# Transformer block with attention, spatial gating and a squared-ReLU feed-forward network

A Trainium2 kernel in Tile, and a series of changes to it. Each change is traced through the code, then its result is given.

The kernel runs projection units on the PE, feeding attention, a spatial gating branch and output projections, then a feed-forward network of two products, each built from the seven block products P1 to P7. The fp32 operands of the projections and of both products are split into a high and a low `F32R` part, and three matmuls per block accumulate in PSUM banks of `ps_mm` and `ps_ax`. ScalarE and VectorE split operands and evacuate banks, and with GpSimd they compute norms, while DMAs load weights and pass sums, factors and the residual through DRAM tiles. Small generators in `tasks`, advanced by `tick`, interleave their instructions with the main loops; the PE is under `manual_schedule`, so its instructions keep the order of the code. Tile orders all other accesses by their dependencies and hands out slots per tag: eight `s8` slots each in `sr_pool` and `sl_pool`, and two in `sx_pool`.

## The inputs

The reference program's inputs, by name, type and shape:

~~~text
x: float32 [1, 512, 2048]
norm_mix_g: float32 [1, 2048]
w_in: float32 [1, 2048, 5128]
b_f: float32 [1, 8]
gmlp_ln_g: float32 [1, 1024]
gmlp_ln_b: float32 [1, 1024]
w_s: float32 [1, 8, 128, 128]
b_s: float32 [1, 8, 128]
attn_out_g: float32 [1, 1024]
gmlp_out_g: float32 [1, 1024]
w_out: float32 [1, 2048, 2048]
norm_ffn_g: float32 [1, 2048]
w_ff1: float32 [1, 2048, 8192]
w_ff2: float32 [1, 8192, 2048]
norm_final_g: float32 [2048]
~~~

## The kernel

This version passes the check below. Parts that the changes do not touch are left out, as marked.

~~~python
import math
from contextlib import ExitStack
import concourse.bass as bass
from concourse import mybir
from concourse.masks import make_identity
from concourse._compat import with_exitstack
F32 = mybir.dt.float32
F32R = mybir.dt.float32r
BF16 = mybir.dt.bfloat16
AF = mybir.ActivationFunctionType
ALU = mybir.AluOpType
AX = mybir.AxisListType
PE = mybir.EngineType.PE
P = 128
D = 2048
S = 512
NT = S // P
KT = D // P
DA = 1024
H = 8
DFF = 8192
NU = DFF // 512
EPS = 1e-6
GELU_C = math.sqrt(2.0 / math.pi)
GELU_B = 0.044715
MASKED = -1.0e30
G_MIX, G_OUT, G_FFN, B_S, B_F, G_LAST = 0, 16, 32, 48, 56, 57
AHEAD = 3
@with_exitstack
def hybrid_block(ctx, tc, xT, win, wf_in, wout, w1, w2, cols_in, ln_in, ws_in, out):
    nc = tc.nc
    const = ctx.enter_context(tc.tile_pool(name="const", bufs=1))
    sm = ctx.enter_context(tc.tile_pool(name="sm", bufs=4))
    raw_pool = ctx.enter_context(tc.tile_pool(name="raw_pool", bufs=4))
    dram = ctx.enter_context(tc.tile_pool(name="dram", bufs=1, space=bass.MemoryType.DRAM))
    left_stack, right_stack = ExitStack(), ExitStack()
    def pool(name, bufs, side, stack=ctx):
        return stack.enter_context(tc.tile_pool(name=name, bufs=bufs, side=side, reuse_waits="tile"))
# ... lines 39 to 44 left out
    ps_mm = ctx.enter_context(tc.tile_pool(name="ps_mm", bufs=6, space=bass.MemoryType.PSUM))
    ps_ax = ctx.enter_context(tc.tile_pool(name="ps_ax", bufs=1, space=bass.MemoryType.PSUM))
    ctx.enter_context(tc.manual_schedule(engines={PE}))
    def s8(name, dtype=F32, where=None):
        return (where or sr_pool).tile([P, 4, 512], dtype, tag="s8", name=name)
    def t2(name, dtype=F32):
        return t2_pool.tile([P, 512], dtype, tag="t2", name=name)
    def mm(name):
        return ps_mm.tile([P, 512], F32, tag="mm", name=name)
    def ax(name, which=0):
        return ps_ax.tile([P, 512], F32, tag=f"ax{which}", name=name)
    def f(ap):
        return ap.bitcast(F32)
    warm = t2("warm").bitcast(BF16)[:, 0:512]
    nc.vector.memset(warm, 0.0)
    nc.scalar.copy(sm.tile([P, 1], F32, tag="rs", name="act_warm"), warm[:, 0:1])
    ident = const.tile([P, P], F32, name="ident")
    make_identity(nc, ident)
    ones_r = const.tile([P, P], F32R, name="ones_r")
    nc.gpsimd.memset(f(ones_r), 1.0)
    neg_half = const.tile([P, 1], F32, name="neg_half")
    nc.gpsimd.memset(neg_half, -0.5)
    one_col = const.tile([P, 1], F32, name="one_col")
    nc.gpsimd.memset(one_col, 1.0)
    mask = const.tile([P, P], F32, name="mask")
# ... lines 70 to 72 left out
    cols = const.tile([P, 73], F32, name="cols")
    pwarm = ax("pwarm")
    for _ in range(12):
        nc.tensor.matmul(pwarm, lhsT=warm[:, 0:P], rhs=warm, start=True, stop=True)
    xh4, xl4 = ([s8(f"{n}{c}", F32R, sl_pool) for c in range(4)] for n in ("xh", "xl"))
    xh, xl = ([x4[k // 4][:, k % 4, :] for k in range(KT)] for x4 in (xh4, xl4))
    ss1 = const.tile([P, 512], F32, tag="ssum", name="ss1")
    xr = [s8(f"xr{c}") for c in range(4)]
    nc.scalar.dma_start(out=cols, in_=cols_in)
    def load_x(k, n, eng=None):
        (eng or nc.sync).dma_start(out=xr[k // 4][:, k % 4:k % 4 + n, :], in_=xT[k:k + n].rearrange("k p c -> p k c"))
    def split_x(k):
        t = xr[k // 4][:, k % 4, :]
        nc.scalar.copy(xh[k], t)
        nc.vector.tensor_tensor(xl[k], t, f(xh[k]), ALU.subtract)
    def square_x(k):
        t = xr[k // 4][:, k % 4, :]
        if k == 0:
            nc.scalar.activation(ss1, t, AF.Square)
        else:
            nc.scalar.activation(t, t, AF.Square)
            nc.gpsimd.tensor_tensor(ss1, ss1, t, ALU.add)
    def inv_root(dst, src, n, m, eps=EPS):
        nc.vector.tensor_scalar(dst, src, 1.0 / n, eps, ALU.mult, ALU.add)
        nc.gpsimd.tensor_tensor(dst, dst, neg_half[:, 0:1].broadcast_to([P, m]), ALU.pow)
    def sum_inv_root(r, ss, n, name, bank=None):
        pr = bank or ax(f"pr_{name}", 1)
        for tb in range(NT):
            nc.tensor.matmul(pr[:, tb:tb + 1], lhsT=ss[:, tb * P:(tb + 1) * P], rhs=one_col,
                             start=True, stop=True)
        inv_root(r, pr[:, 0:NT], n, NT)
    def spread_parts(r, name):
        dg, dh, dl = t2(f"dg_{name}"), t2(f"dh_{name}", F32R), t2(f"dl_{name}", F32R)
        for tb in range(NT):
            nc.vector.tensor_scalar(dg[:, tb * P:(tb + 1) * P], ident, r[:, tb:tb + 1], None, ALU.mult)
        nc.scalar.copy(dh, dg)
        nc.vector.tensor_tensor(dl, dg, f(dh), ALU.subtract)
        return dh, dl
    def spread(dst, dh, dl, name):
        pb = ax(f"pb_{name}", 1)
        nc.tensor.matmul(pb, lhsT=ones_r, rhs=dh, start=True, stop=False)
        nc.tensor.matmul(pb, lhsT=ones_r, rhs=dl, start=False, stop=True)
        nc.vector.tensor_copy(dst, pb)
    def mm3(ps, ah, al, bh, bl, start, stop):
        nc.tensor.matmul(ps, lhsT=ah, rhs=bh, start=start, stop=False)
        nc.tensor.matmul(ps, lhsT=ah, rhs=bl, start=False, stop=False)
        nc.tensor.matmul(ps, lhsT=al, rhs=bh, start=False, stop=stop)
    def split_w(raw, gcol, name, pool, tags):
        wh = pool.tile([P, 512], F32R, tag=tags[0], name=f"wh_{name}")
        wl = pool.tile([P, 512], F32R, tag=tags[1], name=f"wl_{name}")
        if gcol is None:
            nc.scalar.copy(wh, raw)
            nc.vector.tensor_tensor(wl, raw, f(wh), ALU.subtract)
        else:
            g = cols[:, gcol:gcol + 1]
            nc.scalar.activation(wh, raw, AF.Copy, scale=g)
            nc.vector.scalar_tensor_tensor(wl, raw, g, f(wh), ALU.mult, ALU.subtract)
        return wh, wl
    def load_pair(src, name, parts=1):
        raw = raw_pool.tile([P, 2, 512], F32, tag="raw", name=f"raw_{name}")
        flat = raw.rearrange("p a b -> p (a b)")
        for i in range(parts):
            c = slice(i * 1024 // parts, (i + 1) * 1024 // parts)
            nc.sync.dma_start(out=flat[:, c], in_=src[:, c])
        return raw
    units = []
    def unit(name, src, piece, nk, gcol, act, feature_major, done, pre=None, split=None, post=None):
        units.append(dict(name=name, src=src, piece=piece, nk=nk, gcol=gcol, act=act,
                          feature_major=feature_major, done=done, pre=pre, split=split,
                          post=post))
    tasks = []
    def start_task(gen, wait=1):
        tasks.append([wait, gen])
    def tick():
        for t in list(tasks):
            t[0] -= 1
            if t[0] <= 0:
                try:
                    t[0] = next(t[1])
                except StopIteration:
                    tasks.remove(t)
# ... lines 154 to 156 left out
        def prepare(i):
            u, k = steps[i]
            if u["pre"]:
                u["pre"](k)
            if k % 2 == 0:
                raws[0] = load_pair(u["src"][u["piece"] + k // 2], f"{u['name']}_{k}", 2 if u["pre"] and i == 0 else 1)
            if u["split"]:
                u["split"](k)
            ready[i] = split_w(raws[0][:, k % 2, :], None if u["gcol"] is None else u["gcol"] + k,
                               f"{u['name']}_{k}", w_pool, ("wh", "wl"))
            if u["post"]:
                u["post"](k)
# ... lines 169 to 188 left out
    def xact(k):
        return xh[k], xl[k]
    r1 = const.tile([P, NT], F32, name="r1")
    rB = const.tile([P, 512], F32, tag="rB", name="rB")
    def norm1_task():
        sum_inv_root(r1, ss1, D, "mix")
        parts = spread_parts(r1, "mix")
        yield 2
        spread(rB, *parts, "mix")
    v_half = {}
    def v_done(half):
        def done(ps):
            vh, vl = s8(f"vh{half}", F32R), s8(f"vl{half}", F32R)
            for tb in range(NT):
                r = r1[:, tb:tb + 1]
                nc.scalar.activation(vh[:, tb, :], ps[tb], AF.Copy, scale=r)
                nc.vector.scalar_tensor_tensor(vl[:, tb, :], ps[tb], r, f(vh[:, tb, :]), ALU.mult, ALU.subtract)
            v_half[half] = (vh, vl)
            if half == 0:
                gates()
        return done
    nFr = const.tile([P, 512], F32R, tag="nF", name="nFr")
    nFq = const.tile([P, NT, H], F32, name="nFq")
    gate = {}
    def gates_load():
        wf = t2("wf")[:, 0:P].rearrange("p (k c) -> p k c", c=H)
        nc.sync.dma_start(out=wf, in_=wf_in)
        gate["wf"], gate["wf2"] = wf, s8("wf2", F32R)
        nc.gpsimd.memset(gate["wf2"].bitcast(F32), 0.0)
        nc.gpsimd.memset(nFr.bitcast(F32), 0.0)
    def gates_prepare():
        wf_g = t2("wf_g")[:, 0:P].rearrange("p (k c) -> p k c", c=H)
        nc.vector.tensor_tensor(wf_g, gate["wf"], cols[:, 0:KT].unsqueeze(2).broadcast_to([P, KT, H]), ALU.mult)
        wf2_v = gate["wf2"].rearrange("p a b -> p (a b)").rearrange("p (k c) -> p k c", c=P)
        nc.scalar.copy(wf2_v[:, :, 0:H], wf_g)
        nc.vector.tensor_tensor(wf2_v[:, :, 32:32 + H], wf_g, f(wf2_v[:, :, 0:H]), ALU.subtract)
        gate["w"] = wf2_v
    def gates():
        pz = ax("pz")
        for k in range(KT):
            nc.tensor.matmul(pz, lhsT=gate["w"][:, k, :], rhs=xh[k], start=(k == 0), stop=False)
            nc.tensor.matmul(pz, lhsT=gate["w"][:, k, :], rhs=xl[k], start=False, stop=(k == KT - 1))
        start_task(gates_task(pz))
# ... lines 232 to 265 left out
    rA = const.tile([P, 512], F32, tag="nF", name="rA")
    attn_h, attn_l = [None] * 2, [None] * 2
    def qk_done(u):
        def done(ps):
            qkh, qkl = s8(f"qkh{u}", F32R), s8(f"qkl{u}", F32R)
            for m in range(4):
                t = t2(f"qkt{u}_{m}")
                nc.vector.scalar_tensor_tensor(t, ps[m], 1.0 / math.sqrt(128.0) if m < 2 else 1.0, rB,
                                               ALU.mult, ALU.mult)
                nc.scalar.copy(qkh[:, m, :], t)
                nc.vector.tensor_tensor(qkl[:, m, :], t, f(qkh[:, m, :]), ALU.subtract)
            qk[u] = (qkh, qkl)
            heads.append(2 * u)
            heads.append(2 * u + 1)
        return done
    heads = []
    def attention_task():
        for h in range(H):
            while not heads:
                yield 1
            heads.pop(0)
            start_task(head_task(h), 2)
            yield 8
    def head_task(h):
# ... lines 290 to 292 left out
        sel = sm.tile([P, P], F32R, tag="sel", name=f"sel{h}", bufs=2)
# ... lines 294 to 302 left out
        def scores(qb):
# ... lines 304 to 308 left out
            mx = sm.tile([P, 2], F32, tag="mx", name=f"mx{h}_{qb}")
# ... lines 310 to 318 left out
            rs = sm.tile([P, 1], F32, tag="rs", name=f"rs{h}_{qb}")
# ... lines 320 to 322 left out
        def transposes(qb):
            q = slice(qb * P, (qb + 1) * P)
            pT = ax(f"pT{h}_{qb}", 1)
            for kb in range(qb + 1):
                nc.tensor.transpose(pT[:, kb * P:(kb + 1) * P], p[qb][:, kb * P:(kb + 1) * P], ident)
            pTv = pT.rearrange("p (k c) -> p k c", c=P)[:, 0:qb + 1, :]
            nc.scalar.copy(pth[:, 0:qb + 1, q], pTv)
            nc.vector.tensor_tensor(ptl[:, 0:qb + 1, q], pTv, f(pth[:, 0:qb + 1, q]), ALU.subtract)
# ... lines 331 to 351 left out
        if h % 4 == 0:
            attnT[h // 4] = s8(f"attnT{h // 4}")
        a = attnT[h // 4][:, h % 4, :]
        nc.scalar.copy(a, pO)
        if h == 0:
            attnT["ss"] = const.tile([P, 512], F32, tag="ssum", name="ssa")
            nc.gpsimd.tensor_tensor(attnT["ss"], a, a, ALU.mult)
        else:
            sq = t2(f"sqa{h}")
            nc.gpsimd.tensor_tensor(sq, a, a, ALU.mult)
            nc.gpsimd.tensor_tensor(attnT["ss"], attnT["ss"], sq, ALU.add)
        if h == H - 1:
            yield 3
            r = sm.tile([P, NT], F32, tag="rt", name="rt_attn")
            sum_inv_root(r, attnT["ss"], DA, "attn")
            parts = spread_parts(r, "attn")
            yield 5
            spread(rA, *parts, "attn")
    def attn_split_task():
        for c in range(2):
            attn_h[c], attn_l[c] = (s8(f"{n}{c}", F32R, sl_pool if c else None) for n in ("ah", "al"))
            for j in range(4):
                nc.scalar.copy(attn_h[c][:, j, :], attnT[c][:, j, :])
                nc.vector.tensor_tensor(attn_l[c][:, j, :], attnT[c][:, j, :], f(attn_h[c][:, j, :]), ALU.subtract)
                yield 1
    def gelu_take(ps, dst):
        for tb in range(NT):
            nc.scalar.activation(dst[:, tb, :], ps[tb], AF.Copy, scale=r1[:, tb:tb + 1])
    def gelu_twice(z, name):
        w = t2(f"w{name}")
        nc.scalar.activation(w, z, AF.Square)
        nc.vector.scalar_tensor_tensor(w, w, 1.0 / GELU_B, z, ALU.add, ALU.mult)
        nc.scalar.activation(w, w, AF.Tanh, scale=GELU_C * GELU_B)
        nc.vector.scalar_tensor_tensor(z, w, 1.0, z, ALU.add, ALU.mult)
    gv, gvh, gvl = {}, {}, {}
    bn = const.tile([P, NT, 2, 6], F32, name="bn")
    mv = const.tile([P, NT, 2], F32, name="mv")
    rstd = const.tile([P, NT], F32, name="rstd")
    gate_w = {}
    def spatial_weight(h):
        ws = sm.tile([P, P], F32, tag="sel", name=f"ws{h}", bufs=2)
        wsh = sm.tile([P, P], F32R, tag="wsh", name=f"wsh{h}", bufs=2)
        wsl = sm.tile([P, P], F32R, tag="wsl", name=f"wsl{h}", bufs=2)
        nc.gpsimd.dma_start(out=ws, in_=ws_in[h])
        nc.gpsimd.affine_select(out=ws, in_=ws, pattern=[[1, P]], compare_op=ALU.is_ge,
                                fill=0.0, base=0, channel_multiplier=-1)
        nc.scalar.copy(wsh, ws)
        nc.vector.tensor_tensor(wsl, ws, f(wsh), ALU.subtract)
        gate_w[h] = wsh, wsl
    def zv_done(c):
        def done(ps):
            gv[c] = s8(f"gv{c}")
            gelu_take(ps, gv[c])
            start_task(zv_task(c))
        return done
    def zv_task(c):
# ... lines 408 to 417 left out
        for tb in range(NT):
            nc.vector.bn_aggr(mv[:, tb, :], bn[:, tb, :, :].rearrange("p a b -> p (a b)"))
        inv_root(rstd.unsqueeze(2), mv[:, :, 1:2], 1.0, NT, 4.0 * EPS)
        yield 1
        for cc in range(2):
            gvh[cc], gvl[cc] = s8(f"gvh{cc}", F32R), s8(f"gvl{cc}", F32R)
            for tb in range(NT):
                g = gv[cc][:, tb, :]
                nc.vector.scalar_tensor_tensor(g, g, mv[:, tb, 0:1], ln[:, cc, :], ALU.subtract, ALU.mult)
                nc.vector.scalar_tensor_tensor(g, g, rstd[:, tb:tb + 1], ln[:, 2 + cc, :], ALU.mult, ALU.add)
                nc.scalar.copy(gvh[cc][:, tb, :], g)
                nc.vector.tensor_tensor(gvl[cc][:, tb, :], g, f(gvh[cc][:, tb, :]), ALU.subtract)
                yield 1
    ssg = const.tile([P, NT, 2], F32, name="ssg")
    rg = const.tile([P, NT], F32, name="rg")
    rG = const.tile([P, 512], F32, tag="rB", name="rG")
    gm_h, gm_l = [None] * 2, [None] * 2
    def zu_done(c):
        def done(ps):
            u = s8(f"u{c}", F32, sx_pool)
            gelu_take(ps, u)
            start_task(mix_task(c, u))
            if c == 1:
                start_task(load_x4())
        return done
    def mix_task(c, u):
        def mix(j):
            h = 4 * c + j
            hc = slice(j * P, (j + 1) * P)
            pm = ax(f"pm{h}").rearrange("p (t c) -> p t c", c=P)
            wsh, wsl = gate_w[h]
            mm3(pm, wsh, wsl, gvh[c][:, :, hc], gvl[c][:, :, hc], True, True)
            nc.vector.scalar_tensor_tensor(u[:, :, hc], pm, cols[:, B_S + h:B_S + h + 1], u[:, :, hc],
                                           ALU.add, ALU.mult)
        def turn(j):
            if j == 0:
                gm_h[c], gm_l[c] = s8(f"gh{c}", F32R), s8(f"gl{c}", F32R)
            pg = ax(f"pg{c}_{j}", 1 - j % 2)
            for tb in range(NT):
                nc.tensor.transpose(pg[:, tb * P:(tb + 1) * P], u[:, tb, j * P:(j + 1) * P], ident)
            nc.scalar.copy(gm_h[c][:, j, :], pg)
            nc.vector.tensor_tensor(gm_l[c][:, j, :], pg, f(gm_h[c][:, j, :]), ALU.subtract)
        for tb in range(NT):
            gelu_twice(u[:, tb, :], f"zu{c}_{tb}")
            spatial_weight(4 * c + tb) if tb < 2 else None
            yield 1
        yield 2
        mix(0)
        spatial_weight(4 * c + 2)
        yield 1
        mix(1)
        spatial_weight(4 * c + 3)
        yield 2
        mix(2)
        yield 1
        mix(3)
        turn(0)
        if c == 0:
            start_task(attn_split_task())
        yield 2
        turn(1)
        yield 1
        turn(2)
        for tb in range(NT):
            nc.scalar.activation(t2(f"sqg{c}_{tb}"), u[:, tb, :], AF.Square, accum_out=ssg[:, tb, c:c + 1])
        if c == 1:
            nc.vector.tensor_reduce(rg, ssg, axis=AX.X, op=ALU.add)
            inv_root(rg, rg, DA, NT, 4.0 * EPS)
            parts = spread_parts(rg, "gm")
        yield 1
        turn(3)
        if c == 1:
            yield 4
            spread(rG, *parts, "gm")
    oa = {}
    ffn = {}
    part = {}
    x4 = {}
    def load_x4():
        for c in range(4):
            x4[c] = s8(f"x4_{c}", F32, sl_pool)
            for i in range(2):
                nc.sync.dma_start(out=x4[c][:, 2 * i:2 * i + 2, :],
                                  in_=xT[4 * c + 2 * i:4 * c + 2 * i + 2].rearrange("k p c -> p k c"))
                yield 3
    def a_done(c):
        def done(ps):
            if c != 2:
                oa[c] = s8(f"oa{c}", F32, sx_pool if c < 2 else sl_pool)
            for m in range(4):
                k = 4 * c + m
                o = part[k] = t2(f"part{k}") if c == 2 else oa[c][:, m, :]
                nc.vector.tensor_tensor(o, ps[m], rA, ALU.mult)
                nc.gpsimd.tensor_tensor(o, o, x4[c][:, m, :], ALU.add)
        return done
    def g_done(c):
        def done(ps):
            if c == 3:
                stage["first"] = first_product()
                next(stage["first"])
            if c == 2:
                oa[c] = s8(f"oa{c}")
            for m in range(4):
                k = 4 * c + m
                o, t = oa[c][:, m, :], t2(f"x2_{k}")
                nc.vector.tensor_tensor(t, ps[m], rG, ALU.mult)
                nc.vector.tensor_tensor(o, part[k], t, ALU.add)
                if k == 0:
                    ffn["ss"] = const.tile([P, 512], F32, tag="ssum", name="ssf")
                    nc.scalar.activation(ffn["ss"], o, AF.Square)
                else:
                    nc.scalar.activation(t, o, AF.Square)
                    nc.gpsimd.tensor_tensor(ffn["ss"], ffn["ss"], t, ALU.add)
            start_task(turn_x2(c), 6)
            scale_x2(c)
            if c < 2:
                make_forms(c, range(NF))
            elif c == 2:
                make_forms(c, (A11, A12))
            else:
                make_forms(2, (S1, S2, S3, S4, A22))
                make_forms(3, (A11, A12, S1, S2, S3, S4, A22))
            if c == 3:
                start_task(norm2_task(), 6)
        return done
    r2 = const.tile([P, NT], F32, name="r2")
    x2d = [dram.tile([P, NT, 512], F32, name=f"x2d{c}") for c in range(4)]
    def turn_x2(c):
        for m in range(4):
            xt = t2(f"x2t{c}_{m}")
            pt = mm(f"px{c}_{m}") if c == 3 else ax(f"px{c}_{m}", m % 2)
            for tb in range(NT):
                nc.tensor.transpose(pt[:, tb * P:(tb + 1) * P], oa[c][:, m, tb * P:(tb + 1) * P], ident)
            nc.scalar.copy(xt, pt)
            nc.sync.dma_start(out=x2d[c][:, :, m * P:(m + 1) * P], in_=xt.rearrange("p (t c) -> p t c", c=P))
            yield 2
    def norm2_task():
        r = sm.tile([P, NT], F32, tag="rt", name="rt_ffn")
        sum_inv_root(r, ffn["ss"], D, "ffn", mm("pr_ffn"))
        nc.vector.tensor_tensor(r2, r, r, ALU.mult)
        yield 1
    NF = 7
    A11, A12, A22, S1, S2, S3, S4 = range(NF)
    P1, P2, P3, P4, P5, P6, P7 = range(1, 8)
    left = {P1: A11, P2: A12, P3: S4, P4: A22, P5: S1, P6: S2, P7: S3}
    usual = (P1, P2, P5, P6, P7, P3, P4)
    fac = [dram.tile([NF, P, 1024], F32, name=f"fac{u}") for u in range(NU)]
    stage = {}
    here = tc.keep_in_program_order
    def pairs(t):
        return t.rearrange("p (q c) -> p q c", q=2)
    t1d = [dram.tile([4, P, 512], F32, name=f"t1d{u}") for u in range(NU)]
    t3d = [dram.tile([4, P, 512], F32, name=f"t3d{u}") for u in range(NU)]
    def w1_block(u, j, c, n):
        return w1[8 * u + 2 * j:8 * u + 2 * j + 2][:, :, c:c + n].rearrange("q p c -> p q c")
    def sums_task():
        for u in range(NU):
            for j in range(4):
                b11, b12, b22 = (b_pool.tile([P, 512], F32, tag=f"b{i}", name=f"b{u}{j}{i}") for i in range(3))
                for b, c in ((b12, 256), (b11, 0), (b22, 768)):
                    here(nc.sync.dma_start(out=pairs(b), in_=w1_block(u, j, c, 256)))
                yield 2
                here(nc.vector.tensor_tensor(b11, b11, b12, ALU.add))
                here(nc.vector.tensor_tensor(b22, b22, b12, ALU.add))
                yield 1
                here(nc.sync.dma_start(out=t1d[u][j], in_=b11))
                here(nc.sync.dma_start(out=t3d[u][j], in_=b22))
                yield 2
    forms, x2g = {}, {}
    def scale_x2(c):
        xg, sx = (s8(f"{n}{c}", F32, sx_pool if c > 1 else None) for n in ("xg", "sx"))
        for m in range(4):
            k = 4 * c + m
            nc.scalar.activation(xg[:, m, :], oa[c][:, m, :], AF.Copy, scale=cols[:, G_FFN + k:G_FFN + k + 1])
        xv = xg.rearrange("p (i r) c -> p r i c", r=2)
        a11, a12, a21, a22 = (xv[:, r, :, t:t + 256] for t in (0, 256) for r in range(2))
        s1, s2, s3, s4 = (pairs(sx[:, i, :]) for i in range(4))
        nc.vector.tensor_tensor(s1, a21, a22, ALU.subtract)
        nc.vector.tensor_tensor(s2, s1, a11, ALU.subtract)
        nc.vector.tensor_tensor(s3, a11, a21, ALU.subtract)
        nc.vector.tensor_tensor(s4, a12, s2, ALU.add)
        x2g[c] = [a11, a12, a22, s1, s2, s3, s4]
    def make_forms(c, which):
        for i in which:
            if c % 2 == 0:
                forms[i, c // 2] = (sr_pool if c // 2 else sl_pool).tile([P, 4, 2, 256], F32R, tag="s8", name=f"form{i}_{c}")
            t = forms[i, c // 2][:, 2 * (c % 2):2 * (c % 2) + 2]
            nc.scalar.copy(t[:, :, 0, :], x2g[c][i])
            nc.vector.tensor_tensor(t[:, :, 1, :], x2g[c][i], f(t[:, :, 0, :]), ALU.subtract)
    def first_product():
        groups = [(u, j, p) for u in range(NU) for j in range(4) for p in usual]
        blocks, ready, banks = {}, {}, {}
        def load(u, j):
            if u >= NU:
                return
            b11, t1, t3 = (pairs(t2(f"{n}_{u}{j}")) for n in ("b11", "t1", "t3"))
            r = raw_pool.tile([P, 2, 512], F32, tag="raw", name=f"r{u}{j}")
            nc.sync.dma_start(out=b11, in_=w1_block(u, j, 0, 256))
            nc.sync.dma_start(out=r, in_=w1_block(u, j, 512, 512))
            nc.sync.dma_start(out=t1, in_=pairs(t1d[u][j]))
            nc.sync.dma_start(out=t3, in_=pairs(t3d[u][j]))
            blocks[u, j] = {P1: b11, P2: r[:, :, 0:256], P3: r[:, :, 256:512], P4: t1, P5: t1, P6: t1, P7: t3}
        def prepare(i):
            u, j, p = groups[i]
            b = blocks[u, j]
            if p == P6:
                nc.vector.tensor_tensor(b[P6], b[P6], b[P3], ALU.add)
            if p == P4:
                nc.vector.tensor_tensor(b[P4], b[P4], b[P2], ALU.add)
            wh = w_pool.tile([P, 512], F32R, tag="wh", name=f"fh{u}{j}_{p}")
            wl = w_pool.tile([P, 512], F32R, tag="wl", name=f"fl{u}{j}_{p}")
            nc.scalar.copy(pairs(wh), b[p])
            nc.vector.tensor_tensor(pairs(wl), b[p], pairs(f(wh)), ALU.subtract)
            ready[i] = wh, wl
            if p == P4:
                load(*divmod(4 * u + j + 2, 4))
        sq = {}
        def square(t):
            nc.scalar.activation(t, t, AF.Relu)
            nc.scalar.activation(t, t, AF.Square)
        def evacuate(u, p):
            ps = banks[p]
            if p == P1:
                sq["a"], sq["b"] = s8(f"sqa{u}_", F32, sx_pool), s8(f"sqb{u}_", F32, sx_pool)
            a0, a1, a2, a3 = (sq["a"][:, i, :] for i in range(4))
            b0, b1, b2, b3 = (sq["b"][:, i, :] for i in range(4))
            add = nc.vector.tensor_tensor
            if p == P1:
                nc.scalar.copy(a0, ps)
            elif p == P2:
                add(a1, a0, ps, ALU.add)
                square(a1)
            elif p == P5:
                nc.scalar.copy(a2, ps)
            elif p == P6:
                add(a3, a0, ps, ALU.add)
            elif p == P7:
                add(b0, a3, ps, ALU.add)
                add(b1, a2, b0, ALU.subtract)
                square(b1)
            elif p == P3:
                add(b2, a2, ps, ALU.add)
                add(b2, b2, a3, ALU.subtract)
                square(b2)
            else:
                add(b0, b0, ps, ALU.add)
                square(b0)
                start_task(factors_task(u, [a1, b2, b1, a0, a3, a2, b3], b0))
        load(0, 0)
        load(0, 1)
        for i in range(3):
            prepare(i)
        yield
        n_ready = 3
        for i, (u, j, p) in enumerate(groups):
            while n_ready < len(groups) and n_ready <= i + 3:
                prepare(n_ready)
                n_ready += 1
            if j == 0:
                banks[p] = ax(f"q{u}_{p}", 0 if p == P3 else 1) if p in (P3, P4) else mm(f"q{u}_{p}")
            if i == len(groups) - 1:
                stage["second"] = second_product()
            wh, wl = ready.pop(i)
            a = forms[left[p], j // 2]
            for q in range(2):
                ah, al = a[:, 2 * (j % 2) + q, 0, :], a[:, 2 * (j % 2) + q, 1, :]
                for m in range(2):
                    c = slice(q * 256 + m * P, q * 256 + (m + 1) * P)
                    d = banks[p][:, m * 256:(m + 1) * 256]
                    for w, (l, r) in enumerate(((wh, ah), (wl, ah), (wh, al))):
                        nc.tensor.matmul(d, lhsT=l[:, c], rhs=r, start=j == 0 and q == 0 and m == 0 and w == 0,
                                         stop=j == 3 and q == 1 and w == 2, skip_group_check=True)
            if i == len(groups) - 1:
                next(stage["second"])
            if j == 3:
                evacuate(u, p)
            if i % 2:
                tick()
    def factors_task(u, form, a21):
        a11, a12, a22, s1, s2, s3, s4 = form
        def put(i):
            t = raw_pool.tile([P, 2, 512], F32R, tag="raw", name=f"fc{u}_{i}")
            nc.scalar.copy(t[:, 0, :], form[i])
            nc.vector.tensor_tensor(t[:, 1, :], form[i], f(t[:, 0, :]), ALU.subtract)
            nc.sync.dma_start(out=fac[u][i], in_=f(t).rearrange("p a c -> p (a c)"))
        yield 1
        nc.vector.tensor_tensor(s1, a21, a22, ALU.subtract)
        nc.vector.tensor_tensor(s3, a11, a21, ALU.subtract)
        for i in (A11, A12):
            put(i)
            yield 1
        nc.vector.tensor_tensor(s2, s1, a11, ALU.subtract)
        nc.vector.tensor_tensor(s4, a12, s2, ALU.add)
        for i in (A22, S1, S3, S2, S4):
            put(i)
            yield 1
    def second_product():
        left_stack.close()
        right_stack.close()
        w2_pool = pool("w2_pool", 3, "left")
        f_lo = pool("f_lo", 1, "left")
        raw2a = pool("raw2a", 2, "left")
# ... lines 720 to 723 left out
        acc = {(th, q): acc_pool.tile([P, 2, 512], F32, name=f"acc{th}{q}") for th in range(2) for q in range(4)}
        NK = NU // 2
        LAST = NK - 1
        final = (P1, P2, P5, P6, P3, P7, P4)
        units2 = [(kc, n) for kc in range(NK) for n in range(2)]
        def order_of(x):
            return final if units2[x] == (LAST, 1) else usual
        groups = [(x, p, h) for x in range(len(units2)) for p in order_of(x) for h in range(2)]
        raws, facs, ready = {}, {}, {}
        B11, B12, B21, B22 = range(4)
        source = {P1: B11, P2: B21, P3: B22, P4: B21, P5: B11, P6: B11, P7: B12}
        follows = {P6: B11, P7: B12, P3: B22, P4: B21}
        def load(x, b, h):
            if x >= len(units2):
                return
            kc, n = units2[x]
            row, col = divmod(b, 2)
            where = {B21: raw2a, B22: raw2b}.get(b, raw_pool)
            t = where.tile([P, 2, 512], F32, tag="raw", name=f"raw{x}_{b}_{h}")
            raws[x, b, h] = t.rearrange("p a b -> p (a b)")
            nc.sync.dma_start(out=raws[x, b, h], in_=w2[((2 * kc + h) * 4 + 2 * n + col) * 2 + row])
        def load_factor(kc, p):
            if kc >= NK:
                return
            t = (f_hi if p in (P7, P3, P4) else f_lo).tile([P, 2, 1024], F32R, tag=f"fac{p}", name=f"fac{kc}_{p}")
            for h in range(2):
                nc.sync.dma_start(out=f(t)[:, h, :], in_=fac[2 * kc + h][left[p]])
            facs[kc, p] = t
        def prepare(i):
            x, p, h = groups[i]
            def raw(b):
                return raws[x, b, h]
            if p == P5:
                nc.vector.tensor_tensor(raw(B11), raw(B11), raw(B12), ALU.add)
            if p == P6:
                nc.vector.tensor_tensor(raw(B11), raw(B11), raw(B22), ALU.add)
            if p == P7:
                nc.vector.tensor_tensor(raw(B12), raw(B12), raw(B22), ALU.add)
            s = raw(source[p])
            wh = w2_pool.tile([P, 1024], F32R, tag="wh", name=f"wh{x}_{p}_{h}")
            wl = w2_pool.tile([P, 1024], F32R, tag="wl", name=f"wl{x}_{p}_{h}")
            nc.scalar.copy(wh, s)
            nc.vector.tensor_tensor(wl, s, f(wh), ALU.subtract)
            if p == P6:
                nc.vector.tensor_tensor(raw(B21), raw(B21), raw(B11), ALU.add)
            ready[i] = wh, wl
            if p in follows:
                load(x + 1, follows[p], h)
        def take(bank, how):
            for t in range(2):
                how(t, bank[t])
        def add_ps(c, op=ALU.add):
            def how(t, ps):
                nc.vector.tensor_tensor(acc[c][:, t, :], acc[c][:, t, :], ps, op)
            return how
        def keep(name):
            s = [w_pool.tile([P, 512], F32, tag=tag, name=f"{name}_{tag}") for tag in ("wh", "wl")]
            def how(t, ps):
                nc.scalar.copy(s[t], ps)
            return s, how
        def add_kept(c, s, first, bank, ps_op, s_op):
            for t in range(2):
                a = acc[c][:, t, :]
                if not first:
                    nc.vector.tensor_tensor(a, a, bank[t], ps_op)
                    nc.vector.tensor_tensor(a, a, s[t], s_op)
                elif ps_op is ALU.subtract:
                    nc.vector.tensor_tensor(a, s[t], bank[t], ALU.subtract)
                else:
                    nc.vector.tensor_tensor(a, bank[t], s[t], s_op)
        sums = const.tile([P, NT, 4], F32, name="sums")
        rl = const.tile([P, NT], F32, name="rl")
        def load_x2(th, q):
            t = y_pool.tile([P, 2, 512], F32, tag="y", name=f"x2l{th}{q}")
            nc.sync.dma_start(out=t, in_=x2d[q][:, 2 * th:2 * th + 2, :])
            return t
        def settle(th, q, x2l):
            a = acc[th, q]
            for t in range(2):
                tb = 2 * th + t
                nc.vector.scalar_tensor_tensor(a[:, t, :], a[:, t, :], r2[:, tb:tb + 1], x2l[:, t, :],
                                               ALU.mult, ALU.add)
                nc.scalar.activation(x2l[:, t, :], a[:, t, :], AF.Square, accum_out=sums[:, tb, q:q + 1])
        def finish(th):
            tbs = slice(2 * th, 2 * th + 2)
            r = rl[:, tbs]
            nc.vector.tensor_reduce(r, sums[:, tbs, :], axis=AX.X, op=ALU.add)
            inv_root(r, r, D, 2)
            for q in range(4):
                for t in range(2):
                    a, rt = acc[th, q][:, t, :], rl[:, 2 * th + t:2 * th + t + 1]
                    if t:
                        nc.scalar.activation(a, a, AF.Copy, scale=rt)
                    else:
                        nc.vector.tensor_scalar(a, a, rt, None, ALU.mult)
            yield 3
            for q in range(4):
                y = y_pool.tile([P, 4, 256], F32, tag="y", name=f"y{th}{q}")
                for jj in range(2):
                    ps = mm(f"pt{th}{q}{jj}")
                    for j in range(2):
                        for t in range(2):
# ... lines 826 to 841 left out
        def evacuate(x, p):
            kc, n = units2[x]
            first, end = kc == 0, kc == LAST
            o = order_of(x)
            name = f"{x}_{p}"
            lo, hi = 2 * n, 2 * n + 1
            X, Y, Z = banks["X"], banks.get("Y"), banks.get("Z")
            def done(c):
                if end:
                    settle(*c, x2_for[c])
            if p == P1:
                kept[1], how = keep(f"k1_{x}")
                take(X, how)
                if end:
                    for c in ((0, lo), (0, hi), (1, hi), (1, lo)):
                        x2_for[c] = load_x2(*c)
            elif p == P2:
                add_kept((0, lo), kept[1], first, Y, ALU.add, ALU.add)
                done((0, lo))
            elif p == P6:
                kept[2], how = keep(f"k2_{x}")
                take(X, how)
            elif p == P5:
                kept[5], how = keep(f"k5_{x}")
                take(Z, how)
            elif p == P7:
                add_kept((1, hi), kept[5], first, X, ALU.subtract, ALU.add)
                if o is final:
                    take(X, add_ps((1, lo)))
                done((1, hi))
            elif p == P3:
                add_kept((0, hi), kept[2], first, Z, ALU.add, ALU.subtract)
                done((0, hi))
                if o is final:
                    start_task(finish(0), 1)
            elif p == P4:
                b = banks["W"] if o is final else X
                if first:
                    take(b, lambda t, ps: nc.scalar.copy(acc[1, lo][:, t, :], ps))
                else:
                    take(b, add_ps((1, lo)))
                done((1, lo))
                if o is final:
                    start_task(finish(1), 1)
        x2_for = {}
        for p, b in ((P1, B11), (P2, B21), (P5, B12), (P6, B22)):
            load_factor(0, p)
            for h in range(2):
                load(0, b, h)
        for p in (P7, P3, P4):
            load_factor(0, p)
        for i in range(3):
            prepare(i)
        yield
        n_ready = 3
        for i, (x, p, h) in enumerate(groups):
            while n_ready < len(groups) and n_ready <= i + 2:
                prepare(n_ready)
                n_ready += 1
            kc, n = units2[x]
            chain = {P1: "X", P6: "X", P7: "X", P4: "X", P2: "Y", P5: "Z", P3: "Z"}[p]
            new = p in (P1, P2, P5)
            if p == P4 and order_of(x) is final:
                chain, new = "W", True
            if h == 0 and new:
                banks[chain] = [mm(f"b{chain}{x}_{t}") for t in range(2)]
            wh, wl = ready.pop(i)
            a = facs[kc, p]
            for j in range(2):
                for t in range(2):
                    c = slice(j * 256 + t * P, j * 256 + (t + 1) * P)
                    ah, al = a[:, h, c], a[:, h, 512 + j * 256 + t * P:512 + j * 256 + (t + 1) * P]
                    bh, bl = wh[:, j * 512:(j + 1) * 512], wl[:, j * 512:(j + 1) * 512]
                    start, stop = new and h == 0 and j == 0, h == 1 and j == 1
                    for w, (l, r) in enumerate(((ah, bh), (ah, bl), (al, bh))):
                        nc.tensor.matmul(banks[chain][t], lhsT=l, rhs=r, start=start and w == 0,
                                         stop=stop and w == 2, skip_group_check=True)
            if h == 1:
                evacuate(x, p)
                if n == 1:
                    load_factor(kc + 1, p)
            tick()
        while tasks:
            tick()
    def first_load(k):
        if k == 0:
            load_x(0, 1)
            load_x(1, 1, nc.scalar)
        elif k % 2 == 0:
            load_x(k, 2)
    def first_post(k):
        square_x(k)
        if k == 4:
            gates_load()
        if k == 12:
            gates_prepare()
        if k == KT - 1:
            start_task(norm1_task(), AHEAD)
    def in_unit(i, name, feature_major, done, *hooks):
        unit(name, win, 8 * i, KT, G_MIX, xact, feature_major, done, *hooks)
# ... lines 942 to 951 left out
    def a_unit(c):
        unit(f"oa{c}", wout, 8 * c, 8, G_OUT,
             lambda k: (attn_h[k // 4][:, k % 4, :], attn_l[k // 4][:, k % 4, :]), True, a_done(c))
    def g_unit(c):
        unit(f"og{c}", wout, 8 * c + 4, 8, G_OUT + 8,
             lambda k: (gm_h[k // 4][:, k % 4, :], gm_l[k // 4][:, k % 4, :]), True, g_done(c))
# ... lines 958 to 968 left out
def _pieces(np, w):
    k, c = w.shape
    return w.reshape(k // 256, 2, P, c // 512, 512).transpose(3, 0, 2, 1, 4).reshape(-1, P, 1024)
def kernel(**inputs):
# ... lines 973 to 1002 left out
    for name, v in laid.items():
        v = _np.ascontiguousarray(v)
        arrays[f"in_{name}_dram"] = v
        args.append(nc.dram_tensor(f"in_{name}_dram", v.shape, _mybir.dt.from_np(v.dtype), kind="ExternalInput").ap())
    args.append(nc.dram_tensor("out_0_dram", (D, S), F32, kind="ExternalOutput").ap())
# ... lines 1008 to 1012 left out
~~~

## The check

Each version is built for the chip and then run in the instruction-level simulator with its race detector on. The run must end, and the outputs must be finite and agree with the reference within bounds. A version can fail by a data race (a PSUM bank conflict among them), a semaphore race, a deadlock, NaN or inf, wrong values, a read of memory that it has not written, or a refusal by the build. The simulator fills memory that was never written with NaN and refuses most reads of bytes that still belong to an earlier tile. Tile gives a tile its slot at its first write; tiles of one tag take their slots in the order in which the code first writes them, while other ready work may be reordered; a deadlock over slots is found when the kernel is built.

## Change 1, to the kernel above

~~~diff
--- before.py
+++ after.py
@@ -695,22 +695,20 @@
                 tick()
     def factors_task(u, form, a21):
         a11, a12, a22, s1, s2, s3, s4 = form
-        def put(i):
-            t = raw_pool.tile([P, 2, 512], F32R, tag="raw", name=f"fc{u}_{i}")
-            nc.scalar.copy(t[:, 0, :], form[i])
-            nc.vector.tensor_tensor(t[:, 1, :], form[i], f(t[:, 0, :]), ALU.subtract)
-            nc.sync.dma_start(out=fac[u][i], in_=f(t).rearrange("p a c -> p (a c)"))
         yield 1
         nc.vector.tensor_tensor(s1, a21, a22, ALU.subtract)
         nc.vector.tensor_tensor(s3, a11, a21, ALU.subtract)
-        for i in (A11, A12):
-            put(i)
-            yield 1
         nc.vector.tensor_tensor(s2, s1, a11, ALU.subtract)
         nc.vector.tensor_tensor(s4, a12, s2, ALU.add)
-        for i in (A22, S1, S3, S2, S4):
-            put(i)
-            yield 1
+        for i in range(0, NF, 2):
+            n = min(2, NF - i)
+            yield 2
+            t = raw_pool.tile([P, 2, 512], F32R, tag="raw", name=f"fc{u}_{i}")
+            for k in range(n):
+                nc.scalar.copy(t[:, k, :], form[i + k])
+                nc.vector.tensor_tensor(form[i + k].bitcast(F32R), form[i + k], f(t[:, k, :]), ALU.subtract)
+                nc.sync.dma_start(out=fac[u][i + k][:, 512:1024], in_=form[i + k])
+            nc.sync.dma_start(out=fac[u][i:i + n, :, 0:512].rearrange("i p c -> p i c"), in_=f(t)[:, 0:n, :])
     def second_product():
         left_stack.close()
         right_stack.close()
~~~

The change computes all factor sums first, writes each low part over its own form, and stores factors in pairs with separate DMAs for high and low halves. Two things are to be checked: whether every form's full value has had its last reader before its low part overwrites it, and whether the `sqa` and `sqb` slots stay owned until the delayed stores to `fac[u]` have read them.

`form` is a1, b2, b1, a0, a3, a2, b3, and `a21` is b0. The four sums read `a21`, `a22`, `a11`, `s1`, `a12` and `s2` as full values, and all four stand ahead of the loop. Inside the loop a form is read by its own `nc.scalar.copy` and its own subtract, and that subtract is the write that replaces it. Tile orders these accesses in code order, so no full value is lost. `fac[u]` still holds the high part in columns 0 to 511 and the low part in 512 to 1023, where `load_factor`'s users look for them.

`evacuate(u, P4)` starts the task at group 28u + 27, and `tick` runs at odd groups. For u below 15 the sums fall at 28u + 29, the stores at 28u + 33, 37, 41 and 45. The next `sqa` is first written in `evacuate(u + 1, P1)`, at group 28u + 49, and the next `sqb` in `evacuate(u + 1, P7)`, at 28u + 53; after u = 15 none follows. Each store is thus an earlier access of the old tiles, and their slots are released only after those DMAs. No store needs a later `sx_pool` tile, so the wait ends.

Verdict: it passes the check.

Result: the version passed the check.

## Change 2, to the kernel above

~~~diff
--- before.py
+++ after.py
@@ -585,7 +585,7 @@
                 yield 2
     forms, x2g = {}, {}
     def scale_x2(c):
-        xg, sx = (s8(f"{n}{c}", F32, sx_pool if c > 1 else None) for n in ("xg", "sx"))
+        xg, sx = s8(f"xg{c}", F32, sx_pool), s8(f"sx{c}", F32, sx_pool)
         for m in range(4):
             k = 4 * c + m
             nc.scalar.activation(xg[:, m, :], oa[c][:, m, :], AF.Copy, scale=cols[:, G_FFN + k:G_FFN + k + 1])
~~~

The change allocates `xg` and `sx` of columns 0 and 1 from `sx_pool`, as columns 2 and 3 already were. Two things are to be checked: whether `sx_pool` has slots for `xg0`, `sx0`, `xg1` and `sx1` while `oa0` and `oa1` wait for `turn_x2`, and whether the later `sr_pool` tiles, `oa2` and the forms, still take slots without waiting on work that needs them.

`sx_pool` has two `s8` slots, and `a_done` gives them to `oa0` and `oa1`. The a units, taken in the order of c, come before `og0`: the seven forms that `g_done(0)` puts into `sl_pool` stay until `first_product`, and with `x4_3`, which `a_done(3)` reads, they would fill all eight slots and leave none for `oa3`.

`g_done(0)` calls `scale_x2(0)`, whose `nc.scalar.activation(xg[:, m, :], oa[c][:, m, :], ...)` makes the first write of `xg0`. The first slot's tile, `oa0`, is the input of that very instruction, so it cannot be released before `xg0` has a slot. The second slot's tile, `oa1`, is the input of `xg1` in `scale_x2(1)`, and `xg1` carries the same tag and is first written after `xg0` and `sx0`. So `xg0` waits for `oa0` or `oa1`, `oa0` waits for `xg0`, and `oa1` waits for `xg1`, which waits for `xg0`.

`sr_pool` does not decide: it has four tiles fewer to hold. The forms of column 0 are made from `xg0` and `sx0`, so the matmuls of `first_product` wait as well, and the build finds the deadlock.

Verdict: it deadlocks.

Result: the version deadlocked.

~~~text
DeadlockException: Deadlock detected!
Tile b911_5682 (needed by I-5684, InstDMACopy from kernel.py::578) is waiting for a slot of tag 'b1' of pool 'b_pool' (bufs=1); all of that tag's slots are held by b901_5533.
Tile xg0_5592 (needed by I-5594, InstActivation from kernel.py::591) is waiting for a slot of tag 's8' of pool 'sx_pool' (bufs=2); all of that tag's slots are held by oa0_4836, oa1_5067.
Tile r10_6688 (needed by I-6690, InstDMACopy from kernel.py::616) is waiting for a slot of tag 'raw' of pool 'raw_pool' (bufs=4); all of that tag's slots are held by r00_6241, r01_6249, r02_6395, r03_6554.
Tile fh00_7_6343 (needed by I-6345, InstTensorCopy from kernel.py::629) is waiting for a slot of tag 'wh' of pool 'w_pool' (bufs=4); all of that tag's slots are held by fh00_1_6254, fh00_2_6258, fh00_5_6262, fh00_6_6326.
[cut]
~~~

## Change 3, to the kernel above

~~~diff
--- before.py
+++ after.py
@@ -508,7 +508,8 @@
                 k = 4 * c + m
                 o = part[k] = t2(f"part{k}") if c == 2 else oa[c][:, m, :]
                 nc.vector.tensor_tensor(o, ps[m], rA, ALU.mult)
-                nc.gpsimd.tensor_tensor(o, o, x4[c][:, m, :], ALU.add)
+                nc.gpsimd.tensor_tensor(o, o, f(xh[k]), ALU.add)
+                nc.gpsimd.tensor_tensor(o, o, f(xl[k]), ALU.add)
         return done
     def g_done(c):
         def done(ps):
~~~

The change has `a_done` add `xh[k]` and then `xl[k]` where it added the reloaded `x4[c]`, while `load_x4` still runs. Two things are to be checked: whether the `xh` and `xl` tiles still own their `sl_pool` slots when `a_done` reads them, given the later `s8` tiles there, and whether `xh[k]` plus `xl[k]` restores the input closely enough for the output bounds.

`xh4` and `xl4` are eight `s8` tiles, one for each of the eight slots of `sl_pool`. With the diff, `a_done(c)` reads `f(xh[k])` and `f(xl[k])` for k = 4c to 4c + 3, that is tile c of each group. None of the eight can be released before the `a_done` with its number has run.

`attn_split_task` takes `ah1` and `al1` from the same pool. The first write of `ah1` therefore waits for one of the eight. Each `a_done(c)` evacuates the banks of unit `oa{c}`, and `a_unit` has eight steps: its lambda passes `attn_h[k // 4]` and `attn_l[k // 4]`, so k = 4 to 7 multiply by `ah1` and `al1`. `ah1` waits for an `xh` or `xl` tile, that tile for `a_done(c)`, `a_done(c)` for its unit's matmuls, and those for `ah1`. This holds for each c from 0 to 3. The `x4` tiles still queue for the same slots and free none.

As to values, `xl[k]` is the input minus `xh[k]`, so the sum restores the input up to the rounding of `xl[k]`; the build stops before that matters.

Verdict: it deadlocks.

Result: the version deadlocked.

~~~text
DeadlockException: Deadlock detected!
Tile ah1_4586 (needed by I-4588, InstTensorCopy from kernel.py::374) is waiting for a slot of tag 's8' of pool 'sl_pool' (bufs=8); all of that tag's slots are held by xh0_126, xh1_127, xh2_128, xh3_129, xl0_130, xl1_131, xl2_132, xl3_133.
Tile wsh6_4782 (needed by I-4786, InstTensorCopy from kernel.py::398) is waiting for a slot of tag 'wsh' of pool 'sm' (bufs=2); all of that tag's slots are held by wsh4_4623, wsh5_4661.
Tile b710_4708 (needed by I-4712, InstDMACopy from kernel.py::579) is waiting for a slot of tag 'b0' of pool 'b_pool' (bufs=1); all of that tag's slots are held by b700_4555.
Tile b721_4850 (needed by I-4852, InstDMACopy from kernel.py::579) is waiting for a slot of tag 'b1' of pool 'b_pool' (bufs=1); all of that tag's slots are held by b711_4709.
[cut]
~~~
